# A change to a kernel

A Trainium2 kernel in Tile. Each change is traced through the code before it is run; then its result is given, and at the end why.

## The inputs

From the reference program:

~~~python
D_MODEL = 2048
BATCH = 1
SEQ = 256
DEPTH = 2
GRID_W = 64
POOL_WINDOWS = (2, 4, 8, 16)
POOL_GROUPS = 4
POOL_GROUP_W = D_MODEL // 16
POOL_W = POOL_GROUPS * POOL_GROUP_W
ATT_HEAD_DIM = 128
ATT_HEADS = (D_MODEL - POOL_W) // ATT_HEAD_DIM
ATT_KV_HEADS = 4
ATT_GROUP = ATT_HEADS // ATT_KV_HEADS
Q_W = ATT_HEADS * ATT_HEAD_DIM
KV_W = ATT_KV_HEADS * ATT_HEAD_DIM
Q_BLOCK = 128
ROPE_THETA = 10000.0
AB_IN_W = POOL_W + Q_W + 2 * KV_W
AB_OUT_W = POOL_W + Q_W
MLSTM_HEADS = 8
MLSTM_HEAD_DIM = D_MODEL // MLSTM_HEADS
MLSTM_W = MLSTM_HEADS * MLSTM_HEAD_DIM
MLSTM_CHUNK = 64
C_IN_W = 4 * MLSTM_W + 4 * MLSTM_HEADS
FORGET_BIAS = 3.0
D_FF = 5632
CONV_WIDTH = 3
NORM_EPS = 1e-6
kernel_name = "hybrid_pool_gqa_mlstm_convffn_encoder"
_drawn_inputs = setup_inputs
def setup_inputs(seed: int = 0) -> dict:
    key = jax.random.key(seed)
    ks = jax.random.split(key, 20)
    n_even = (DEPTH + 1) // 2
    n_odd = DEPTH // 2
    f32 = jnp.float32
    def dense(k, shape, fan_in):
        return jax.random.normal(k, shape, f32) * (fan_in ** -0.5)
    def gain(k, shape):
        return 1.0 + 0.02 * jax.random.normal(k, shape, f32)
    x = jax.random.normal(ks[0], (BATCH, SEQ, D_MODEL), f32)
    norm_mix = gain(ks[1], (DEPTH, D_MODEL))
    norm_ffn = gain(ks[2], (DEPTH, D_MODEL))
    w_in_ab = dense(ks[3], (n_even, D_MODEL, AB_IN_W), D_MODEL)
    pool_w = dense(ks[4], (n_even, POOL_GROUPS, POOL_GROUP_W, POOL_GROUP_W), POOL_GROUP_W)
    pool_scale = gain(ks[5], (n_even, POOL_W))
    q_norm = gain(ks[6], (n_even, ATT_HEAD_DIM))
    k_norm = gain(ks[7], (n_even, ATT_HEAD_DIM))
    w_out_ab = dense(ks[8], (n_even, AB_OUT_W, D_MODEL), AB_OUT_W)
    w_in_c = dense(ks[9], (n_odd, D_MODEL, C_IN_W), D_MODEL)
    gate_base = jnp.array([0.0, FORGET_BIAS, 0.0, FORGET_BIAS], f32)[None, :, None]
    b_gate_c = (gate_base + 0.1 * jax.random.normal(ks[10], (n_odd, 4, MLSTM_HEADS), f32)).reshape(
        n_odd, 4 * MLSTM_HEADS
    )
    h_norm_c = gain(ks[11], (n_odd, MLSTM_W))
    w_out_c = dense(ks[12], (n_odd, MLSTM_W, D_MODEL), MLSTM_W)
    w_up = dense(ks[13], (DEPTH, D_MODEL, 2 * D_FF), D_MODEL)
    conv_w = dense(ks[14], (DEPTH, CONV_WIDTH, 2 * D_FF), CONV_WIDTH)
    conv_b = 0.02 * jax.random.normal(ks[15], (DEPTH, 2 * D_FF), f32)
    w_down = dense(ks[16], (DEPTH, D_FF, D_MODEL), D_FF)
    return {
        "x": x,
        "norm_mix": norm_mix,
        "norm_ffn": norm_ffn,
        "w_in_ab": w_in_ab,
        "pool_w": pool_w,
        "pool_scale": pool_scale,
        "q_norm": q_norm,
        "k_norm": k_norm,
        "w_out_ab": w_out_ab,
        "w_in_c": w_in_c,
        "b_gate_c": b_gate_c,
        "h_norm_c": h_norm_c,
        "w_out_c": w_out_c,
        "w_up": w_up,
        "conv_w": conv_w,
        "conv_b": conv_b,
        "w_down": w_down,
    }
def setup_inputs(seed=0):
    import zlib
    import numpy as np
    out = dict(_drawn_inputs(seed))
    spreads = {}
    factors = {'pool_scale': 4.151,
     'q_norm': 8.0,
     'k_norm': 8.0,
     'h_norm_c': 23.05,
     'norm_ffn': 3.138,
     'conv_b': 3.208}
    for name, (base, spread) in spreads.items():
        noise = np.random.default_rng([zlib.crc32(name.encode()), seed]).standard_normal(out[name].shape)
        drawn = base * np.exp(spread * noise) if base else spread * noise
        out[name] = jnp.asarray(drawn.astype(out[name].dtype))
    for name, factor in factors.items():
        out[name] = (out[name] * factor).astype(out[name].dtype)
    return out
~~~

## The kernel

This version passes the check below. Parts that the changes do not touch are left out, as marked.

~~~python
from contextlib import ExitStack
import numpy as np
import concourse.bass as bass
import concourse.tile as tile
from concourse import mybir
from concourse._compat import with_exitstack
F32 = mybir.dt.float32
F32R = mybir.dt.float32r
AF = mybir.ActivationFunctionType
ALU = mybir.AluOpType
AX = mybir.AxisListType
PSUM = bass.MemoryType.PSUM
P = 128
D = 2048
S = 256
KT = D // P
# ... lines 17 to 19 left out
HD = 128
# ... lines 21 to 25 left out
MD = 256
DFF = 5632
FT = DFF // P
FCH = [4, 8, 8, 8, 8, 8]
CH = 8
NEG = -1.0e30
NGATE = 96 + 8
# ... lines 33 to 40 left out
C_PSC = C_CONV + 2 * 88 * 4
# ... lines 42 to 44 left out
A_COS = A_QN + 512
# ... lines 46 to 51 left out
class Stream:
# ... lines 53 to 55 left out
        self.w, self.hl = {}, {}
        self.n_load = self.n_split = self.at = 0
        self.more = None
        self.made, self.make, self.dpool = {}, make, dpool
# ... lines 60 to 64 left out
    def load(self, pieces=1):
# ... lines 66 to 69 left out
        if kind == "made":
            width = n = CH * P
            at = 0
            for part in src:
                part = self.made[part[0]][:, part[1] * 512 : part[2] * 512] if isinstance(part, tuple) else part
                to = at + part.shape[-1]
                self.nc.sync.dma_start(w[:, at:to], part)
                at = to
# ... lines 78 to 85 left out
        for step in self.make.pop(i, ()):
            self.make_step(*step)
    def made_tile(self, key):
        if key not in self.made:
            self.made[key] = self.dpool.tile([P, 2048], F32, tag=f"G{key}", name=f"G{key}")
        return self.made[key]
    def make_step(self, key, full, part, src):
        pin, sync, add = self.tc.keep_in_program_order, self.nc.sync, self.nc.gpsimd
        G = self.made_tile(key)
# ... lines 95 to 103 left out
        else:
            at = 1024 if part == 2 else 1536
# ... lines 106 to 121 left out
    def split(self, then=None):
# ... lines 123 to 125 left out
        hl = self.home(i, False).tile([P, 2, CH * P], F32R, tag="hl", name=f"hl{i}")
# ... lines 127 to 130 left out
        self.hl[i] = hl
# ... lines 132 to 141 left out
    def next(self):
        i = self.at
        self.ahead(i)
        self.at += 1
        return self.hl.pop(i)
class Weave:
# ... lines 148 to 150 left out
    def add(self, gen, delay=0.0):
        self.q.append([self.t + delay, gen])
# ... lines 153 to 171 left out
    def until(self, done):
        while not done():
            ran = False
            for e in sorted(self.q, key=lambda e: e[0]):
                self.t = max(self.t, e[0])
                ran = self._run(e)
                if ran:
                    break
            assert ran, "no task can run"
@with_exitstack
def trunk(ctx: ExitStack, tc: tile.TileContext, gx, xT, xn, call, catt, cml, weights, make, out):
    nc = tc.nc
    v, a, g, pe = nc.vector, nc.scalar, nc.gpsimd, nc.tensor
    def pool(name, bufs, **kw):
        return ctx.enter_context(tc.tile_pool(name=name, bufs=bufs, **kw))
# ... lines 187 to 189 left out
    wp = pool("wraw", 6)
    sp = pool("wsplit", 4)
    smp = pool("small", 2)
# ... lines 193 to 199 stand in the diff
    x = xp.tile([P, 2, D], F32, tag="x", name="x")
    made = pool("made", 1, space=bass.MemoryType.DRAM)
    st = Stream(tc, wp, sp, made, weights, make, 5, 2)
    gx0 = actp.tile([P, NG + 2 * S], F32, tag="B0", name="gx0")
    ctx.enter_context(tc.manual_schedule(engines={mybir.EngineType.PE}))
    first = ExitStack()
    first.enter_context(tc.manual_schedule(engines={
# ... lines 207 to 209 left out
    st.load(2)
    st.load(2)
    for i in range(2, 8):
        nc.sync.dma_start(a_x[:, 2 * i : 2 * i + 2, :], xT[:, 2 * i - 2 : 2 * i, :])
        st.n_load < 5 and st.load()
    wv = Weave()
    ident = cst[:, C_ID : C_ID + P]
    ones = cst[:, C_ONE : C_ONE + P]
    def gain(n, k):
        c = n * KT + k
# ... lines 220 to 222 left out
    def rsqrt(ss, n, scale, name):
        t = smp.tile([P, n], F32, tag=f"rv{n}", name=f"rv_{name}")
        v.tensor_scalar(t, ss, scale, EPS, ALU.mult, ALU.add)
# ... lines 226 to 230 left out
        v.tensor_scalar(e, e, -0.5, 1.5, ALU.mult, ALU.add)
        v.tensor_mul(e, e, y)
        return e
    mhalf = cp.tile([P, 8], F32, tag="mhalf", name="mhalf")
# ... lines 235 to 241 stand in the diff
        pe.matmul(wps[:, :256], warm[:, :P], warm, start=True, stop=True, skip_group_check=True)
    class Norm:
        def __init__(self, n):
            self.n = n
            self.xx = actp.tile([P, KT, 2, S], F32R, tag="A", name=f"xx{n}")
            self.ss = smp.tile([P, 2, NB], F32, tag="nss", name=f"nss{n}")
            self.blocks, self.R, self.rcol = 0, None, None
        def at(self, k):
            wv.until(lambda: self.blocks > k // 4)
            return self.xx[:, k]
        def add(self, b):
            self.squares(b)
# ... lines 254 to 260 stand in the diff
                        pe.transpose(tr[:, j, t * P : t * P + P], x[:, t, c : c + P], ident)
                for j in range(2):
                    self.parts(k + j, tr[:, j])
# ... lines 264 to 269 left out
        def high(self, j, src, gn):
            a.activation(self.xx[:, j, 0, :], src, AF.Copy, scale=gn)
        def low(self, j, src, gn):
            v.scalar_tensor_tensor(
                self.xx[:, j, 1, :], src, gn,
                self.xx[:, j, 0, :].bitcast(F32), ALU.mult, ALU.subtract)
        def squares(self, b):
            for t in range(2):
                sq = sm1.tile([P, 512], F32, tag="sq", name=f"sq{self.n}_{b}{t}")
                a.activation(sq, x[:, t, b * 512 : b * 512 + 512], AF.Square, accum_out=self.ss[:, t, b : b + 1])
        def finish(self):
            n = self.n
            yield from wv.wait(lambda: self.blocks == NB)
            s2 = smp.tile([P, 2], F32, tag="nsum", name=f"nsum{n}")
            v.tensor_reduce(s2, self.ss, AX.X, ALU.add)
            self.rcol = rsqrt(s2, 2, 1.0 / D, f"n{n}")
            yield 2.5
            if n % 2 == 0:
                rr = dram.tile([2, P], F32, tag="rr", name=f"rr{n}")
                g.dma_start(rr.rearrange("t p -> p t"), self.rcol)
                R = sm1.tile([P, S], F32, tag="R", name=f"R{n}")
                g.dma_start(R.rearrange("p (t q) -> p t q", t=2), rr.unsqueeze(0).to_broadcast([P, 2, P]))
                self.R = R
                return
            dg = sm1.tile([P, 2 * P + 16], F32, tag="dg", name=f"dg{n}")[:, : 2 * P]
            dg = dg.rearrange("p (t q) -> p t q", t=2)
# ... lines 296 to 302 stand in the diff
            self.R = R
    def stat_group(act, kts, name):
        ps = mmp.tile([P, 2, 2, S], F32, tag="mm", name=name)
        stat_part(ps, act, kts, True, True)
        return ps
    def stat_part(ps, act, kts, first, last):
        n = len(kts)
        hl = None
        for i, k in enumerate(kts):
            if i % 4 == 0:
                hl = st.next()
            src = act(k)
            c = (i % 4) * 2 * P
            for m in range(2):
                mm(ps[:, m].rearrange("p a b -> p (a b)"), hl[:, 0, c + m * P : c + m * P + P],
                   src.rearrange("p a b -> p (a b)"), first and i == 0, False)
            for m in range(2):
                mm(ps[:, m, 1, :], hl[:, 1, c + m * P : c + m * P + P], src[:, 0, :], False,
                   last and i == n - 1)
            wv.tick(0.645)
    def mov_part(ps, act, kts, first, last):
        n = len(kts)
        hl = None
        for i, k in enumerate(kts):
            if i % 2 == 0:
                hl = st.next()
# ... lines 329 to 336 left out
    def mov_group(act, name, width=512, before=None, after=None):
        ps = mmp.tile([P, 2, 512 if width > 256 else width], F32, tag="mm", name=name)
        per = CH * P // width
        hl = None
        for k in range(KT):
            if k % per == 0:
                before and before(k)
                hl = st.next()
# ... lines 345 to 350 left out
            for t, i, j in terms:
                first, last = k == 0 and (width > 256 or t == 0), k == KT - 1 and (width > 256 or t == 1)
# ... lines 353 to 363 left out
    def residual(ps, b, eng=None):
# ... lines 365 to 367 left out
    def out_proj(cat, norm, name, parts, ready):
        pss = [mmp.tile([P, 2, 512], F32, tag="mm", name=f"op{name}_{i}") for i in range(2)]
# ... lines 370 to 381 left out
    def attention_layer(norm, nxt):
        with ExitStack() as es:
# ... lines 384 to 390 left out
            def block(ps, ti, dst, name):
# ... lines 392 to 410 left out
                def scales():
                    s3 = ss.rearrange("p (t h) -> p t h", t=2)
                    rc = norm.rcol.unsqueeze(2).to_broadcast([P, 2, 4])
                    for _ in range(2):
# ... lines 415 to 420 left out
                if name == "k":
                    yield from wv.wait(lambda: norm.blocks == NB)
                    fin = norm.finish()
                    yield next(fin)
# ... lines 425 to 427 left out
                        r4 = rot[:, t, :].rearrange("p (h d) -> p h d", h=4)
                        v.tensor_mul(r4, r4, rq[:, 4 * t : 4 * t + 4].unsqueeze(2).to_broadcast([P, 4, P]))
                    yield 3.0
# ... lines 431 to 437 stand in the diff
                            pe.transpose(tr[:, h, t * P : t * P + P], rot[:, t, c : c + P], ident)
                    d = dst(h2)
                    a.copy(d[:, 0], tr)
                    v.tensor_sub(d[:, 1], tr, d[:, 0].bitcast(F32))
                    if rq is None:
                        rq = scales()
                    yield 0.6
                if name == "k":
                    yield from fin
                return rq
# ... lines 448 to 454 stand in the diff
                    mm(sc[:, t, :], q_h, kt[:, 0, kv, :], t == 0, False)
                    mm(sc[:, t, :], q_h, kt[:, 1, kv, :], False, False)
                    mm(sc[:, t, :], q_l, kt[:, 0, kv, :], False, t == 1)
                mx = smp.tile([P, 2], F32, tag="mx", name=f"mx{h}")
                v.tensor_reduce(mx, sc, AX.X, ALU.max)
                sl = rq[:, :, h % 4]
                v.scalar_tensor_tensor(mx, mx, -1.0, sl, ALU.mult, ALU.mult)
                pr = tp.tile([P, 2, S], F32, tag="pr", name=f"pr{h}")
                sm = smp.tile([P, 2], F32, tag="sm", name=f"sm{h}")
                for t in range(2):
                    a.activation(pr[:, t, :], sc[:, t, :], AF.Exp, bias=mx[:, t : t + 1], scale=sl[:, t : t + 1],
                                 accum_out=sm[:, t : t + 1])
                v.reciprocal(sm, sm)
                for t in range(2):
                    a.activation(pr[:, t, :], pr[:, t, :], AF.Copy, scale=sm[:, t : t + 1])
                if h % 2:
                    wv.free["qt"] += 1
# ... lines 472 to 478 stand in the diff
                pt = tp.tile([P, 2, 2, S], F32R, tag="pt", name=f"pt{h}")
                a.copy(pt[:, 0], tr)
                v.tensor_sub(pt[:, 1], tr, pt[:, 0].bitcast(F32))
# ... lines 482 to 488 stand in the diff
                    mm(ov[:, 0, :], v_h, pt[:, 0, s_, :], s_ == 0, False)
                    mm(ov[:, 0, :], v_h, pt[:, 1, s_, :], False, False)
                    mm(ov[:, 0, :], v_l, pt[:, 0, s_, :], False, s_ == 1)
                c = cat(4 + h)
                a.copy(c[:, 0, :], ov[:, 0, :])
                v.tensor_sub(c[:, 1, :], ov[:, 0, :], c[:, 0, :].bitcast(F32))
                done.add(h)
            def xx(k):
                return norm.xx[:, k]
            def ahead(k):
                if k + 3 < KT:
                    norm.parts(k + 2, a_x[:, k + 2])
                    norm.parts(k + 3, a_x[:, k + 3])
            def x_in(b):
                nc.sync.dma_start(x[:, :, b * 512 : b * 512 + 512], xn[:, :, b * 512 : b * 512 + 512])
            def squares(k):
                if k < 4:
                    x_in(k // 2 + 2)
                if 2 <= k < 10:
                    norm.squares(k // 2 - 1)
                if k == 8:
                    norm.blocks = NB
                if k == 10:
                    nc.sync.dma_start(cst[:, C_CONV:], call[:, C_CONV:])
            def tables(k):
# ... lines 514 to 518 left out
                if k == 14:
                    for i in range(4):
                        gn = kc[:, A_QN + i * P : A_QN + (i + 1) * P]
                        tr = kc[:, A_COS + (i % 2) * 2 * P : A_COS + (i % 2 + 1) * 2 * P]
# ... lines 523 to 528 left out
            def q_block(ps, qb, gap):
                yield from wv.wait(lambda: qb == 0 or f"q{qb - 1}" in done)
                qt = []
                def dst(i):
                    qt.append(tp.tile([P, 2, 2, S], F32R, tag="qt", name=f"qt{qb}{i}"))
# ... lines 534 to 541 left out
            def pool_group(ps, g2):
# ... lines 543 to 549 left out
                u = gather(tp, ps, f"pool{g2}")
                v.tensor_mul(u, u, bc(norm.R, 2))
                yield 0.6
                pad = tp.tile([P, 2, S + 16], F32, tag="q0", name=f"pad{g2}")
                for j in range(2):
                    gi = 2 * g2 + j
# ... lines 556 to 562 left out
                    while n < w:
                        nx = t1p.tile([P, S + 16], F32, tag=(f"w{j}", f"qt2{j}")[n.bit_length() % 2],
                                      name=f"w{gi}_{n}")
                        ln -= n
                        eng.tensor_add(nx[:, :ln], cur[:, :ln], cur[:, n : n + ln])
                        cur, n = nx, 2 * n
                    o = 8 - w // 2
                    eng.tensor_mul(pad[:, j, :S], cur[:, o : o + S], inv[:, gi])
# ... lines 571 to 577 stand in the diff
                    c = cat(2 * g2 + j)
                    scale = cst[:, C_PSC + 2 * g2 + j : C_PSC + 2 * g2 + j + 1]
                    a.activation(c[:, 0, :], py[:, j, :], AF.Copy, scale=scale)
                    v.scalar_tensor_tensor(c[:, 1, :], py[:, j, :], scale, c[:, 0, :].bitcast(F32),
                                           ALU.mult, ALU.subtract)
                done.add(f"pool{g2}")
# ... lines 584 to 586 left out
            norm.high(*srcs[0])
            def then(j):
                norm.low(*srcs[j])
                if j == 0:
                    norm.high(*srcs[1])
            st.split(then)
            st.sa = 1
            ps = mov_group(xx, "kproj", 512, ahead, tables)
            st.sa = 2
            first.close()
            catb.extend(actp.tile([P, 8, 2, S], F32R, tag=f"B{i}", name=f"cat{i}") for i in range(2))
            wv.add(k_block(ps))
            wv.tick(0.0)
            with tc.manual_schedule(engines={mybir.EngineType.SP}):
                ps = mov_group(xx, "qproj0", after=squares)
            wv.add(q_block(ps, 0, 5.5))
# ... lines 603 to 615 left out
            for g2 in range(2):
                wv.add(pool_group(stat_group(xx, list(range(KT)), f"pool{g2}"), g2))
            need = [set(range(8)), {"pool0", "pool1"}, set(range(8, 12))]
            def ready(i):
                wv.until(lambda: need[i] <= done)
            out_proj(cat, nxt, "0", ATT_PARTS, ready)
    def mlstm_layer(norm, nxt):
        with ExitStack() as es:
# ... lines 624 to 631 left out
            def xx(k):
                return norm.at(k)
            gd = es.enter_context(tc.tile_pool(name="ml_d", bufs=1, space=bass.MemoryType.DRAM)).tile(
                [40, S], F32, tag="gd", name="gd")
            gate = []
            def gates(ps):
                gn = t1p.tile([P, 2, P], F32, tag="arg", name="gn")
                g.memset(gn, 0.0)
                for t in range(2):
                    a.activation(gn[:, t].rearrange("p (c h) -> p c h", c=4)[:, :, :MH],
# ... lines 642 to 648 stand in the diff
                v.tensor_scalar_add(pre, tr, kc[:NGATE, M_BG : M_BG + 1])
                ra = t1p.tile([40, 4, S], F32, tag="og", name="rows_a")
                rb = t1p.tile([40, 4, S], F32, tag="at", name="rows_b")
# ... lines 652 to 655 left out
                a.activation(le, la, AF.Exp, scale=-1.0)
                a.activation(le, le, AF.Ln, bias=1.0)
                v.scalar_tensor_tensor(ll, f, 0.0, le, ALU.min, ALU.subtract)
# ... lines 659 to 661 left out
                v.tensor_tensor_scan(B[0:8], on[0:8], ll[0:8], 0.0, ALU.mult, ALU.add)
                v.tensor_tensor_scan(B[32:40, ::-1], on[32:40], ll[32:40, ::-1], 0.0, ALU.mult, ALU.add)
# ... lines 664 to 666 left out
                v.tensor_add(E, B, M)
                a.activation(E, E, AF.Exp, scale=-1.0)
                gr = kp.tile([40, S], F32, tag="gr", name="gr")
# ... lines 670 to 676 stand in the diff
                        mm(cols[:, j, t, :], src[:, t * P : t * P + P], ident[0:40, 0:40], n == 0, n == 3)
                        n += 1
                mc = kp.tile([P, 2, 8, 2, 2], F32, tag="mc", name="mc")
                for j in range(2):
                    for t in range(2):
                        for d in range(2):
                            v.tensor_copy(mc[:, j, :, t, d], cols[:, j, t, d * 32 : d * 32 + 8])
                gate.extend((gr, mc))
            def scaled(ps, name, scale):
                u = gather(tp, ps, name)
                v.scalar_tensor_tensor(u, u, scale, bc(norm.R, 2), ALU.mult, ALU.mult)
                r = tp.tile([P, 2, 2, S], F32R, tag=name[0] + "hl", name=f"hl_{name}")
# ... lines 689 to 697 left out
            def head(h, q, kk, vt, hh):
                yield from wv.wait(lambda: gate)
                gr, mc = gate
                G = t1p.tile([P, 2, S], F32, tag="G", name=f"G{h}")
                for d in range(2):
                    r = d * 32 + h
                    a.dma_start(G[:, d, :], gd[r : r + 1, :].to_broadcast([P, S]))
                arg = t1p.tile([P, 6 * P], F32, tag="arg", name=f"arg{h}")
                for (t, d, c, n, o), mk in zip(blocks, masks):
                    v.scalar_tensor_tensor(arg[:, o : o + n], G[:, d, c : c + n], mc[:, 0, h, t, d : d + 1],
# ... lines 708 to 714 stand in the diff
                        mm(qk[:, t, :], q_h, kk[:, 0, e, :], t == 0 and e == 0, False)
                        mm(qk[:, t, :], q_h, kk[:, 1, e, :], False, False)
                        mm(qk[:, t, :], q_l, kk[:, 0, e, :], False, t == 1 and e == 1)
                den = smp.tile([P, 4], F32, tag="den", name=f"den{h}")
                for i, (t, d, c, n, o) in enumerate(blocks):
                    v.scalar_tensor_tensor(arg[:, o : o + n], qk[:, t, c : c + n], 1.0, arg[:, o : o + n],
                                           ALU.mult, ALU.mult, accum_out=den[:, i : i + 1])
                r = smp.tile([P, 4], F32, tag="denr", name=f"denr{h}")
                v.scalar_tensor_tensor(r, den, -1.0, den, ALU.mult, ALU.max)
# ... lines 724 to 726 left out
                v.tensor_scalar_mul(A[:, 0, :], arg[:, P : 3 * P], r[:, 1:2])
                v.scalar_tensor_tensor(A[:, 0, 0:P], arg[:, 0:P], r[:, 0:1], A[:, 0, 0:P], ALU.mult, ALU.add)
                v.tensor_scalar_mul(A[:, 1, :], arg[:, 3 * P : 5 * P], r[:, 2:3])
# ... lines 730 to 736 stand in the diff
                at = t1p.tile([P, 2, 2, S], F32R, tag="at", name=f"at{h}")
# ... lines 738 to 744 stand in the diff
                        vh, vl = (vt[:, i, s_, hh * MD : hh * MD + MD] for i in range(2))
                        mm(av[:, t, :], a_h, vh, t == 0 and s_ == 0, False)
                        mm(av[:, t, :], a_h, vl, False, False)
                        mm(av[:, t, :], a_l, vh, False, t == 1 and s_ == 1)
                ss = smp.tile([P, 2], F32, tag="hss", name=f"hss{h}")
                hn = tp.tile([P, 2, MD], F32, tag="hn", name=f"hn{h}")
                for t in range(2):
                    a.activation(hn[:, t, :], av[:, t, :], AF.Square, accum_out=ss[:, t : t + 1])
                r = rsqrt(ss, 2, 1.0 / MD, f"h{h}")
                for t in range(2):
                    a.activation(hn[:, t, :], av[:, t, :], AF.Copy, scale=r[:, t : t + 1])
                hns[h] = hn
            def gated(ps, heads):
                og = t1p.tile([P, 2, len(heads) * MD], F32, tag="og", name=f"og{heads[0]}")
                for t in range(2):
                    a.activation(og[:, t, :], ps[:, t, :], AF.Exp, scale=nrcol[:, t : t + 1])
                yield 1.2
                for i, h in enumerate(heads):
                    o = og[:, :, i * MD : i * MD + MD]
                    v.tensor_scalar_add(o, o, 1.0)
                    for t in range(2):
                        tc.keep_in_program_order(v.reciprocal(o[:, t], o[:, t]))
                        yield 2.5
                    yield from wv.wait(lambda: h in hns)
# ... lines 769 to 775 stand in the diff
                    for e in range(2):
                        c = cat(2 * h + e)
                        gn = cst[:, C_HN + 2 * h + e : C_HN + 2 * h + e + 1]
                        a.activation(c[:, 0, :], tr[:, e, :], AF.Copy, scale=gn)
                        v.scalar_tensor_tensor(c[:, 1, :], tr[:, e, :], gn, c[:, 0, :].bitcast(F32),
                                               ALU.mult, ALU.subtract)
                    done.add(h)
            hns, done = {}, set()
            wv.add(norm.finish(), 6.0)
            for hp in range(MH // 2):
                vf = t1p.tile([P, 2, 512], F32, tag="vf", name=f"mvf{hp}")
                for c, n in ((0, MD + 32), (MD, MD)) if hp == 0 else ((0, 512),):
                    ps = mov_group(xx, f"mv{hp}_{c}", n)
                    if hp + c == 0:
                        wv.until(lambda: norm.rcol is not None)
                        wv.add(gates(ps))
                    n = min(n, 512 if hp else MD)
                    for t in range(2):
                        a.activation(vf[:, t, c : c + n], ps[:, t, :n], AF.Copy, scale=norm.rcol[:, t : t + 1])
# ... lines 795 to 809 left out
    def ffn_layer(layer, norm, nxt):
        with ExitStack() as es:
# ... lines 812 to 844 left out
            def sums():
                vv = actp.tile([P, 2, KT // 2, S], F32, tag="B1", name=f"v{layer}")
                for h in range(2):
# ... lines 848 to 858 left out
                    v.scalar_tensor_tensor(s2, s1, -1.0, a11, ALU.mult, ALU.subtract)
# ... lines 860 to 862 left out
                    for j in range(4):
                        hi, lo = (sx[:, j, 4 * h : 4 * h + 4, i, :] for i in range(2))
                        a.copy(hi, raw[:, j])
                        v.tensor_sub(lo, raw[:, j], hi.bitcast(F32))
                        yield 2.0
            def product(bank, act, w, c, first, last):
                (xh, xl), (wh, wl) = act, (w[:, j, c : c + 512] for j in range(2))
                mm(bank, xh, wh, first, False)
                mm(bank, xh, wl, False, False)
                mm(bank, xl, wh, False, last)
                wv.tick(0.68)
            def block_of(k, t):
# ... lines 875 to 934 stand in the diff
                            pe.transpose(tr[:, j, t * P : t * P + P], src[:, c : c + P], ident)
                    u = tp.tile([P, 2, S], F32, tag="tb", name=f"tb_{layer}_{f}")
                    a.copy(u, tr)
                    tail(u, f, gt, i0 + n)
                    yield 4.0
# ... lines 940 to 946 stand in the diff
                    ps = pss[i][:, : c1 - c0]
                    wh, wl = (hl[:, j, k % 2 * 512 + c0 : k % 2 * 512 + c1] for j in range(2))
                    xh, xl = (gt[:, k, j, t * P : t * P + P] for j in range(2))
# ... lines 950 to 952 left out
                for k in kts[:-2]:
                    if k % 2 == 0:
                        hl = st.next()
                    for i in range(2):
                        terms(i, k, hl)
                hl = st.next()
                for i, (t, c0, c1) in enumerate(parts):
                    for k in kts[-2:]:
                        terms(i, k, hl)
                    xs = x[:, t, b * 512 + c0 : b * 512 + c1]
                    v.tensor_add(xs, xs, pss[i][:, : c1 - c0])
                    nc.sync.dma_start(out[:, t, b * 512 + c0 : b * 512 + c1], xs)
            def down(c, gt, b):
                kts = list(range(FCH[c]))
                last = c == len(FCH) - 1
                if last and nxt is None and b == NB - 1:
                    down_end(gt, b, kts)
                    return
                ps = mmp.tile([P, 2, 512], F32, tag="mm", name=f"dn{layer}_{c}_{b}")
                for k in range(0, len(kts), 2):
                    mov_part(ps, lambda k: gt[:, k], kts[k : k + 2], k == 0, k == len(kts) - 2)
# ... lines 974 to 976 left out
                if last and nxt is None:
                    nc.sync.dma_start(out[:, :, b * 512 : b * 512 + 512], x[:, :, b * 512 : b * 512 + 512])
                elif last:
                    nxt.add(b)
                yield
            wv.add(norm.finish(), 4.0)
            sx = xsp.tile([P, 4, KT // 2, 2, P], F32R, tag="sx", name=f"sx{layer}")
            n0 = xsp.tile([P, 64], F32, tag="n0", name=f"n0_{layer}")[:, 0:1]
            def sums_ready():
                yield from wv.wait(lambda: norm.R is not None)
                v.tensor_scalar_mul(n0, norm.rcol[:, 0:1], -1.0)
                yield from sums()
# ... lines 989 to 994 stand in the diff
                return gts[c]
            for step in _ffn_plan(layer):
                kind, c = step[:2]
                key = step[:3]
                if key not in run:
# ... lines 1000 to 1006 stand in the diff
            st.la, st.sa, st.more = 5, 2, None
    norms = [Norm(0), None]
    norms[1] = Norm(1)
    attention_layer(norms[0], norms[1])
    norms.append(Norm(2))
    ffn_layer(0, norms[1], norms[2])
    norms.append(Norm(3))
# ... lines 1014 to 1021 left out
def _out_chunks(w, parts):
    t = w.reshape(KT, P, D)
# ... lines 1024 to 1026 left out
    return np.concatenate(out + [some(sum(parts, []), c) for c in range(1024, D, 512)])
def _att_chunks(w_in, w_out):
    pool_w, q_w = 512, HEADS * HD
    cols = [pool_w + q_w, pool_w, pool_w + q_w + 512, pool_w + 512, pool_w + 1024]
    a = [_mov(w_in[:, c : c + 512]) for c in cols]
    a += [_stat(w_in[:, c : c + 256], range(KT)) for c in (0, 256)]
    return np.concatenate(a), _out_chunks(w_out, ATT_PARTS)
def _ml_chunks(w_in, w_out):
    a = []
    for hp in range(MH // 2):
        c = 2 * D + hp * 512
        a.append(_mov(w_in[:, c : c + 512]) if hp else _stat(w_in[:, c + MD : c + 512], range(KT)))
        for h in (2 * hp, 2 * hp + 1):
            for part in (0, 1):
                c = part * D + h * MD
                a.append(_stat(w_in[:, c : c + 256], range(KT)))
        wo = w_in[:, 3 * D + hp * 512 : 3 * D + hp * 512 + 512]
        a.append(_mov(wo))
    return np.concatenate(a), _out_chunks(w_out, ML_PARTS)
def _up_chunks(w):
    t = w.reshape(KT // 4, 4, P, 2, FT, P)
    return np.ascontiguousarray(t.transpose(4, 0, 2, 1, 3, 5)).reshape(FT * (KT // 4), P, CH * P)
def _down_chunks(w):
    out, k0 = [], 0
    for n in FCH:
        rows = w[k0 * P : (k0 + n) * P]
        out += [_mov(rows[:, c : c + 512]) for c in range(0, D, 512)]
# ... lines 1054 to 1061 stand in the diff
    for c, n in enumerate(FCH):
        fill = [("n", c, i) for i in range(n) if not any(u[0] == c and u[1] == i // 4 for u in UNITS[layer])]
        if c:
            per = len(fill) // NB
            fill = sum(([*fill[per * b : per * b + per], ("d", c - 1, b)] for b in range(NB)), [])
            if c == 2 and any(u[:2] == (1, 1) for u in UNITS[layer]):
                fill = [fill[i] for i in (0, 2, 1, 4, 3, 6, 5, 7)]
        for e in fill:
# ... lines 1070 to 1077 stand in the diff
    plan = []
    for e, extra in zip(slots, here):
        plan += [e] + extra
    for b in range(NB):
        plan += [("d", len(FCH) - 1, b)] * (FCH[-1] // 2)
    return plan
def _quad_chunks(w, units):
    four, last = [], []
    for c, h, *_ in units:
        f = sum(FCH[:c]) + 4 * h
        t = w.reshape(KT // 2, 2, P, 2, FT, P)[:, :, :, :, f : f + 4]
        t = t.reshape(KT // 2, 2, P, 2, 2, 2, P).transpose(0, 1, 4, 2, 3, 5, 6).reshape(KT // 2, 2, 2, P, 512)
        b11, b12, b21, b22 = (t[:, k, n] for k in range(2) for n in range(2))
        four.append(np.concatenate([b11, b12, b22, b21], axis=2))
        last.append(np.concatenate([b21[0::2], b21[1::2]], axis=2))
    return [np.ascontiguousarray(np.stack(e)) for e in (four, last)]
def _ffn_order(layer, up, dn, four, last):
    pos, seq = {}, []
    m = KT // 2
    d0 = [sum(FCH[:c]) // 2 * NB for c in range(len(FCH))]
    for step in _ffn_plan(layer):
        kind, c, i = step
        n = pos.get(step, 0)
        pos[step] = n + 1
        if kind == "n":
            seq.append(up[(sum(FCH[:c]) + i) * 4 + n])
        elif kind == "d":
            seq.append(dn[d0[c] + i * (FCH[c] // 2) + n])
# ... lines 1106 to 1122 stand in the diff
            for p in range(KT // 2)]
def _make_steps(make, pairs, places):
    for (key, full, q), (at, gap) in zip(pairs, places):
        for part in range(4):
            make.setdefault(at + part * gap, []).append((key, full, part, q))
def _constants():
# ... lines 1129 to 1132 left out
    inv = (1.0 / (np.float32(THETA) ** (np.arange(0, half, 2, dtype=np.float32) / np.float32(half)))).astype(np.float32)
# ... lines 1134 to 1138 left out
    cs = np.stack([cos.reshape(2, P, HD), sin.reshape(2, P, HD)])
    cs = cs.transpose(2, 0, 1, 3).reshape(P, 512).astype(np.float32)
# ... lines 1141 to 1149 left out
def kernel(**inputs):
# ... lines 1151 to 1154 left out
    cs, invc, masks = _constants()
# ... lines 1156 to 1162 left out
        conv.append(np.stack(parts, axis=2).reshape(P, 88 * 4))
# ... lines 1164 to 1209 left out
    at = len(weights) + len(ml)
# ... lines 1211 to 1221 left out
~~~

## The check

Each version is built for the chip and then run in the instruction-level simulator with its race detector on. The run must end, and the outputs must be finite and agree with the reference within bounds. A version can fail by a data race, a semaphore race, a deadlock, NaN or inf, wrong values, a read of memory that it has not written, or a refusal by the build. The simulator fills memory that was never written with NaN and refuses most reads of bytes that still belong to an earlier tile. Tile gives a tile its slot at its first write; tiles of one tag take their slots in the order in which the code first writes them, while other ready work may be reordered; a deadlock over slots is found when the kernel is built.

## Change 1, to the kernel above

~~~diff
--- before.py
+++ after.py
@@ -193,7 +193,13 @@
     sm1 = pool("small1", 1)
     dram = pool("nd", 2, space=bass.MemoryType.DRAM)
     mmp = pool("mm", 2, space=PSUM)
-    psp = pool("ps", 4, space=PSUM)
+    psp = pool("ps", 1, space=PSUM)
+    turn = [0]
+    def pst(shape, dtype, name, bank=None):
+        if bank is None:
+            bank = turn[0] % 4
+            turn[0] += 1
+        return psp.tile(shape, dtype, tag=f"ps{bank}", name=name)
     cst = cp.tile([P, NC_ALL], F32, tag="call", name="cst")
     gcol = cp.tile([P, NG], F32, tag="gcol", name="gcol")
     a_x = actp.tile([P, KT, S], F32, tag="B1", name="xT")
@@ -235,7 +241,7 @@
     v.memset(mhalf, -0.5)
     warm = x[:, 0, 0:256]
     v.memset(warm, 0.0)
-    wps = psp.tile([P, 512], F32, tag="ps", name="wps")
+    wps = pst([P, 512], F32, name="wps")
     wact = smp.tile([P, 8], F32, tag="qss", name="wact")
     a.activation(wact, mhalf, AF.Copy)
     for i in range(WARM):
@@ -254,7 +260,7 @@
             wv.add(self.block(b), 3.0)
         def block(self, b):
             for k in (4 * b, 4 * b + 2):
-                tr = psp.tile([P, 2, S], F32, tag="ps", name=f"xt{self.n}_{k}")
+                tr = pst([P, 2, S], F32, name=f"xt{self.n}_{k}")
                 for j in range(2):
                     for t in range(2):
                         c = (k + j) * P
@@ -296,7 +302,7 @@
             for t in range(2):
                 v.tensor_scalar_mul(dg[:, t, :], ident, self.rcol[:, t : t + 1])
             yield 1.0
-            pr = psp.tile([P, 512], F32, tag="ps", name=f"npr{n}")
+            pr = pst([P, 512], F32, name=f"npr{n}")
             mm(pr[:, 0:S], ones, dg.rearrange("p a b -> p (a b)"), True, True)
             R = sm1.tile([P, S], F32, tag="R", name=f"R{n}")
             v.tensor_copy(R, pr[:, 0:S])
@@ -431,7 +437,7 @@
                 for h2 in range(2):
                     if name != "k":
                         yield from wv.take("qt")
-                    tr = psp.tile([P, 2, S], F32, tag="ps", name=f"tr_{name}{h2}")
+                    tr = pst([P, 2, S], F32, name=f"tr_{name}{h2}")
                     for h in range(2):
                         for t in range(2):
                             c = (2 * h2 + h) * P
@@ -448,7 +454,7 @@
             def head(h, qt, hh, kt, vt, rq):
                 yield from wv.take("pr")
                 kv = h // GROUP
-                sc = psp.tile([P, 2, S], F32, tag="ps", name=f"sc{h}")
+                sc = pst([P, 2, S], F32, name=f"sc{h}")
                 for t in range(2):
                     q_h = qt[:, 0, hh, t * P : t * P + P]
                     q_l = qt[:, 1, hh, t * P : t * P + P]
@@ -472,7 +478,7 @@
                 yield 5.5 if h < 7 else 6.5
                 yield from wv.take("pt")
                 wv.free["pr"] += 1
-                tr = psp.tile([P, 2, S], F32, tag="ps", name=f"ptr{h}")
+                tr = pst([P, 2, S], F32, name=f"ptr{h}")
                 for s_ in range(2):
                     for t in range(2):
                         pe.transpose(tr[:, s_, t * P : t * P + P], pr[:, t, s_ * P : s_ * P + P], ident)
@@ -482,7 +488,7 @@
                 yield 3.5
                 yield from wv.wait(lambda: "v" in done)
                 wv.free["pt"] += 1
-                ov = psp.tile([P, 2, S], F32, tag="ps", name=f"ov{h}")
+                ov = pst([P, 2, S], F32, name=f"ov{h}")
                 for s_ in range(2):
                     v_h = vt[:, 0, s_, kv * P : kv * P + P]
                     v_l = vt[:, 1, s_, kv * P : kv * P + P]
@@ -571,7 +577,7 @@
                     eng.tensor_sub(pad[:, j, :S], pad[:, j, :S], u[:, j, :])
                     yield 0.6
                 yield 5.0
-                py = psp.tile([P, 2, S], F32, tag="ps", name=f"py{g2}")
+                py = pst([P, 2, S], F32, name=f"py{g2}")
                 for j in range(2):
                     mm(py[:, j, :], pw[:, 2 * g2 + j, :], pad[:, j, :S], True, True)
                 for j in range(2):
@@ -642,7 +648,7 @@
                                  ps[:, t, MD : MD + 32].rearrange("p (c h) -> p c h", c=4),
                                  AF.Copy, scale=norm.rcol[:, t : t + 1])
                 yield 3.0
-                tr = psp.tile([P, S], F32, tag="ps", name="gtr")[:NGATE]
+                tr = pst([P, S], F32, name="gtr")[:NGATE]
                 for t in range(2):
                     pe.transpose(tr[:, t * P : t * P + P], gn[:, t, :NGATE], ident)
                 pre = kp.tile([NGATE, S], F32, tag="pre", name="pre")
@@ -670,7 +676,7 @@
                 v.tensor_copy(gr, gg)
                 a.dma_start(gd, gr)
                 yield 16.0
-                cols = psp.tile([P, 2, 2, 40], F32, tag="ps", name="cols")
+                cols = pst([P, 2, 2, 40], F32, name="cols")
                 n = 0
                 for j, src in enumerate((M, E)):
                     for t in range(2):
@@ -708,7 +714,7 @@
                                            mk, ALU.subtract, ALU.min)
                 a.activation(arg, arg, AF.Exp)
                 yield 5.5
-                qk = psp.tile([P, 2, S], F32, tag="ps", name=f"qk{h}")
+                qk = pst([P, 2, S], F32, name=f"qk{h}")
                 for t in range(2):
                     for e in range(2):
                         q_h, q_l = (q[:, i, e, t * P : t * P + P] for i in range(2))
@@ -730,7 +736,7 @@
                 v.scalar_tensor_tensor(A[:, 1, P:S], arg[:, 5 * P : 6 * P], r[:, 3:4], A[:, 1, P:S],
                                        ALU.mult, ALU.add)
                 yield 5.0
-                tr = psp.tile([P, 2, S], F32, tag="ps", name=f"atr{h}")
+                tr = pst([P, 2, S], F32, name=f"atr{h}")
                 for s_ in range(2):
                     for t in range(2):
                         pe.transpose(tr[:, s_, t * P : t * P + P], A[:, t, s_ * P : s_ * P + P], ident)
@@ -738,7 +744,7 @@
                 a.copy(at[:, 0], tr)
                 v.tensor_sub(at[:, 1], tr, at[:, 0].bitcast(F32))
                 yield 3.2
-                av = psp.tile([P, 2, MD], F32, tag="ps", name=f"av{h}")
+                av = pst([P, 2, MD], F32, name=f"av{h}")
                 for t in range(2):
                     for s_ in range(2):
                         a_h, a_l = (at[:, i, s_, t * P : t * P + P] for i in range(2))
@@ -769,7 +775,7 @@
                     hn = hns[h]
                     tc.keep_in_program_order(v.tensor_mul(hn, hn, o))
                     yield 4.5
-                    tr = psp.tile([P, 2, S], F32, tag="ps", name=f"htr{h}")
+                    tr = pst([P, 2, S], F32, name=f"htr{h}")
                     for e in range(2):
                         for t in range(2):
                             pe.transpose(tr[:, e, t * P : t * P + P], hn[:, t, e * P : e * P + P], ident)
@@ -875,60 +881,98 @@
                 return [norm.xx[:, k, j, t * P : t * P + P] for j in range(2)]
             def sum_of(j, p):
                 return [sx[:, j, p, i, :] for i in range(2)]
+            def part(j, name):
+                return cp1.tile([P, 512], F32, tag=f"c{j}", name=f"c{j}_{name}")
+            def bank(j, name):
+                return pst([P, 512], F32, name=f"p{j}_{name}", bank={1: 0, 5: 1, 6: 2, 4: 3}[j])
+            def first_sums(b1, b5, b6, name):
+                r1 = norm.rcol[:, 1:2]
+                c12, c21, c22 = (part(j, name) for j in (12, 21, 22))
+                a.activation(c12, b1, AF.Copy, scale=n0)
+                a.activation(c21, b1, AF.Copy, scale=r1)
+                a.activation(c22, b5, AF.Copy, scale=r1)
+                v.scalar_tensor_tensor(c12, b6, n0, c12, ALU.mult, ALU.add)
+                return c12, c21, c22
+            def last_sums(b4, b5, b6, c12, c21, c22):
+                r1 = norm.rcol[:, 1:2]
+                v.scalar_tensor_tensor(c21, b6, r1, c21, ALU.mult, ALU.add)
+                v.tensor_add(c22, c22, c21)
+                v.scalar_tensor_tensor(c21, b4, r1, c21, ALU.mult, ALU.subtract)
+                v.scalar_tensor_tensor(c12, b5, n0, c12, ALU.mult, ALU.add)
+            def ends(b1, fs, c, i0, c12, c21, c22, name):
+                c11 = part(11, name)
+                a.activation(c11, b1, AF.Copy, scale=norm.rcol[:, 0:1])
+                gt = g_of(c)
+                wv.add(finish(c12, c22, fs[2:], gt, i0 + 2, name), 3.0)
+                wv.add(finish(c11, c21, fs[:2], gt, i0, name), 11.0)
+            def own_turn():
+                wv.until(lambda: not late)
+                late.update((0, 2))
+            m = KT // 2
             def quads(fs, c, i0, name):
-                def bank(j):
-                    return psp.tile([P, 512], F32, tag="ps", name=f"p{j}_{name}")
-                def part(j):
-                    return cp1.tile([P, 512], F32, tag=f"c{j}", name=f"c{j}_{name}")
-                m = KT // 2
-                r0, r1 = norm.rcol[:, 0:1], norm.rcol[:, 1:2]
+                own_turn()
+                b1, b5, b6, b4 = (bank(j, name) for j in (1, 5, 6, 4))
                 for p in range(m):
-                    ends = p == 0, p == m - 1
-                    if p == 0:
-                        wv.until(lambda: not late)
-                        late.update((0, 2))
+                    first, last = p == 0, p == m - 1
                     hl = st.next()
-                    if p == 0:
-                        b1, b5 = bank(1), bank(5)
-                    product(b1, block_of(2 * p, 0), hl, 0, *ends)
-                    product(b5, sum_of(0, p), hl, 512, *ends)
+                    product(b1, block_of(2 * p, 0), hl, 0, first, last)
+                    product(b5, sum_of(0, p), hl, 512, first, last)
                     yield
                     hl = st.next()
-                    if p == 0:
-                        b6, b4 = bank(6), bank(4)
-                    product(b6, sum_of(1, p), hl, 0, *ends)
-                    product(b4, block_of(2 * p + 1, 1), hl, 512, *ends)
-                    if p == m - 1:
-                        c12, c21, c22 = part(12), part(21), part(22)
-                        a.activation(c12, b1, AF.Copy, scale=n0)
-                        a.activation(c21, b1, AF.Copy, scale=r1)
-                        a.activation(c22, b5, AF.Copy, scale=r1)
-                        v.scalar_tensor_tensor(c12, b6, n0, c12, ALU.mult, ALU.add)
+                    product(b6, sum_of(1, p), hl, 0, first, last)
+                    product(b4, block_of(2 * p + 1, 1), hl, 512, first, last)
+                    if last:
+                        cs = first_sums(b1, b5, b6, name)
                     yield
                 for p in range(m):
+                    last = p == m - 1
                     hl = st.next()
-                    product(b5, sum_of(3, p), hl, 512, False, p == m - 1)
-                    product(b6, sum_of(2, p), hl, 0, False, p == m - 1)
-                    if p == m - 1:
-                        v.scalar_tensor_tensor(c21, b6, r1, c21, ALU.mult, ALU.add)
-                        v.tensor_add(c22, c22, c21)
-                        v.scalar_tensor_tensor(c21, b4, r1, c21, ALU.mult, ALU.subtract)
-                        v.scalar_tensor_tensor(c12, b5, n0, c12, ALU.mult, ALU.add)
+                    product(b5, sum_of(3, p), hl, 512, False, last)
+                    product(b6, sum_of(2, p), hl, 0, False, last)
+                    if last:
+                        last_sums(b4, b5, b6, *cs)
                     yield
                     if p % 2:
                         hl = st.next()
                         for n in range(2):
                             product(b1, block_of(2 * (p - 1 + n) + 1, 0), hl, n * 512, False, p - 1 + n == m - 1)
-                        if p == m - 1:
-                            c11 = part(11)
-                            a.activation(c11, b1, AF.Copy, scale=r0)
-                            gt = g_of(c)
-                            wv.add(finish(c12, c22, fs[2:], gt, i0 + 2, name), 3.0)
-                            wv.add(finish(c11, c21, fs[:2], gt, i0, name), 11.0)
+                        if last:
+                            ends(b1, fs, c, i0, *cs, name)
                         yield
+            def made_quads(fs, c, i0, name):
+                b1, b5, b6 = (bank(j, name) for j in (1, 5, 6))
+                for p in range(m):
+                    first, last = p == 0, p == m - 1
+                    hl = st.next()
+                    product(b1, block_of(2 * p, 0), hl, 0, first, last)
+                    product(b5, sum_of(0, p), hl, 512, first, last)
+                    yield
+                    if p % 2:
+                        hl = st.next()
+                        for n in range(2):
+                            product(b6, sum_of(1, p - 1 + n), hl, n * 512, p - 1 + n == 0, p - 1 + n == m - 1)
+                        if last:
+                            own_turn()
+                            cs = first_sums(b1, b5, b6, name)
+                        yield
+                b4 = bank(4, name)
+                for p in range(m):
+                    first, last = p == 0, p == m - 1
+                    hl = st.next()
+                    product(b4, block_of(2 * p + 1, 1), hl, 0, first, last)
+                    product(b1, block_of(2 * p + 1, 0), hl, 512, False, last)
+                    if last:
+                        ends(b1, fs, c, i0, *cs, name)
+                    yield
+                    hl = st.next()
+                    product(b5, sum_of(3, p), hl, 512, False, last)
+                    product(b6, sum_of(2, p), hl, 0, False, last)
+                    if last:
+                        last_sums(b4, b5, b6, *cs)
+                    yield
             def finish(top, bottom, fs, gt, i0, name):
                 for n, f in enumerate(fs):
-                    tr = psp.tile([P, 2, S], F32, tag="ps", name=f"tr{layer}_{f}")
+                    tr = pst([P, 2, S], F32, name=f"tr{layer}_{f}", bank=3)
                     for j in range(2):
                         for t, src in enumerate((top, bottom)):
                             c = (2 * j + n) * P
@@ -940,7 +984,7 @@
                 late.discard(i0 % 4)
             def down_end(gt, b, kts):
                 parts = [(0, 0, 512), (1, 0, 512)]
-                pss = [psp.tile([P, 512], F32, tag="ps", name=f"end{i}") for i in range(2)]
+                pss = [pst([P, 512], F32, name=f"end{i}") for i in range(2)]
                 n = len(kts)
                 def terms(i, k, hl):
                     t, c0, c1 = parts[i]
@@ -989,6 +1033,7 @@
             wv.add(sums_ready(), 14.0)
             st.la, st.sa, st.more = 7, 3, (lp(f"fw{layer}", 1), lp(f"fh{layer}", 1), st.at + len(_ffn_plan(layer)))
             gts, run, late = {}, {}, set()
+            made = {u[:2] for u in UNITS[layer] if u[4]}
             def g_of(c):
                 if c not in gts:
                     gts[c] = actp.tile([P, 8, 2, S], F32R, tag=f"B{c % 2}", name=f"g{layer}_{c}")
@@ -1000,7 +1045,8 @@
                     f0 = sum(FCH[:c])
                     run[key] = (up(f0 + step[2], g_of(c), step[2]) if kind == "n" else
                                 down(c, gts[c], step[2]) if kind == "d" else
-                                quads([f0 + 4 * step[2] + j for j in range(4)], c, 4 * step[2], f"{layer}_{c}{step[2]}"))
+                                (quads, made_quads)[(c, step[2]) in made](
+                                    [f0 + 4 * step[2] + j for j in range(4)], c, 4 * step[2], f"{layer}_{c}{step[2]}"))
                 next(run[key], None)
             for e in run.values():
                 assert next(e, None) is None
@@ -1054,8 +1100,8 @@
         k0 += n
     return np.concatenate(out)
 UNITS = (
-    ((2, 1, 18, 57, 1), (3, 1, 64, 90, 1), (4, 1, 97, 141, 0), (5, 1, 148, 174, 1)),
-    ((1, 1, 17, 39, 2), (2, 1, 46, 67, 2), (3, 1, 74, 97, 2), (4, 1, 104, 128, 2), (5, 1, 135, 157, 2)),
+    ((2, 1, 18, 57, 1), (3, 1, 58, 88, 1), (4, 1, 95, 143, 0), (5, 1, 144, 174, 1)),
+    ((1, 1, 17, 41, 2), (2, 1, 42, 68, 2), (3, 1, 69, 98, 2), (4, 1, 99, 128, 2), (5, 1, 129, 157, 2)),
 )
 def _ffn_plan(layer):
     slots = []
@@ -1070,8 +1116,8 @@
             slots += [e] * (4 if e[0] == "n" else FCH[e[1]] // 2)
     here = [[] for _ in slots]
     m = KT // 2
-    for c, h, lo, hi, _ in UNITS[layer]:
-        one, two = 2 * m, m + m // 2
+    for c, h, lo, hi, made in UNITS[layer]:
+        one, two = (m + m // 2, 2 * m) if made else (2 * m, m + m // 2)
         step = (hi - lo - 3) / (one + two)
         for k in range(one + two):
             here[int(lo + k * step + (3 if k >= one else 0))].append(("s", c, h))
@@ -1106,17 +1152,22 @@
         else:
             u = [e[:2] for e in UNITS[layer]].index((c, i))
             made = UNITS[layer][u][4]
-            if n >= 2 * m and (n - 2 * m) % 3 == 2:
-                seq.append(last[u, (n - 2 * m) // 3])
-                continue
-            at = n // 2 if n < 2 * m else (n - 2 * m) // 3 * 2 + (n - 2 * m) % 3
-            q, key = four[u, at], f"{layer}{c}{i}_{at}"
-            if n >= 2 * m:
-                seq.append(("made", ((key, 1, 2), q[:, 1024:1536])) if made == 1 else ("left", q[:, 512:1536]))
-            elif n % 2:
-                seq.append(("made", ((key, 2, 4),)) if made else ("chain", q[:, 1024:2048]))
+            if made and n < m + m // 2:
+                p = n // 3 * 2 + n % 3
+                G = f"{layer}{c}{i}_"
+                seq.append(("made", ((f"{G}{p - 2}", 2, 3), (f"{G}{p - 1}", 2, 3))) if n % 3 == 2 else
+                           ("made", (four[u, p][:, 0:512], (f"{G}{p}", 0, 1))))
+            elif made:
+                p = (n - m - m // 2) // 2
+                q, G = four[u, p], f"{layer}{c}{i}_{p}"
+                seq.append(("made", ((G, 3, 4), q[:, 1536:2048])) if n % 2 == 0 else
+                           ("made", ((G, 1, 2), q[:, 1024:1536])) if made == 1 else ("left", q[:, 512:1536]))
+            elif n < 2 * m:
+                q = four[u, n // 2]
+                seq.append(("chain", q[:, 1024:2048]) if n % 2 else ("sum", q[:, 0:1024]))
             else:
-                seq.append(("made", (q[:, 0:512], (key, 0, 1))) if made else ("sum", q[:, 0:1024]))
+                n -= 2 * m
+                seq.append(last[u, n // 3] if n % 3 == 2 else ("left", four[u, n // 3 * 2 + n % 3][:, 512:1536]))
     return seq
 def _pairs(layer, four):
     return [(f"{layer}{c}{h}_{p}", made == 1, four[u, p]) for u, (c, h, _, _, made) in enumerate(UNITS[layer]) if made
~~~

### Trace

1. The diff in order.
   - Pool: `psp` goes from one tag with 4 bufs to tags `ps0`..`ps3` with one buf each. `pst` rotates `turn` unless `bank` is given.
   - `wps`, `xt`, `npr`, `tr_`, `sc`, `ptr`, `ov`, `py`, `gtr`, `cols`, `qk`, `atr`, `av`, `htr`, `end`: moved to `pst`, same shapes.
   - FFN units: helpers `part`, `bank` (b1→0, b5→1, b6→2, b4→3), `first_sums`, `last_sums`, `ends`, `own_turn`. `quads` is rewritten and `made_quads` is new.
   - `finish`: its `tr` is pinned to bank 3.
   - Dispatch: `made` selects `made_quads`.
   - `UNITS` spans, the plan's `one, two`, and the `_ffn_order` chunks all change.

2. Space and shape. Four tags with one bank each are 4 banks, as before. `[P, 512]` F32 and `[P, 2, S]` F32 are each 2 KiB, one bank. `mm` keeps its 2 slots of `[P, 2, 512]`, which is 4 banks. The total is 8 of 8.

3. Can the rotation deadlock outside the units? It is enough that each such tile has its last read written before its bank comes round again. `sc` is read by `tensor_reduce` and the two Exp activations before the next yield. `ptr` is read by `a.copy` and `v.tensor_sub`. `av` is read by Square and Copy with no yield between. `py`, `atr`, `qk`, `htr` and `xt` are alike. The `end` pair takes two consecutive banks. No other `pst` call falls between a tile's creation and its last printed read, except inside the units.

4. Chunk contents for `made_quads`, with m = 8. Phase one: for n = 0, 1 the chunk is `q[:, 0:512]` plus part 0:1 of G, feeding b1 at column 0 and b5 at 512, with p = 0, 1. For n = 2, p = 2, so it loads parts 2:3 of G0 and G1, for b6 at 0 and 512. For n = 11, p = 3*2+2 = 8, giving G6 and G7, which matches p = 7 in the generator. Phase two: n = 12 gives p = 0, (G,3,4) for b4 and `q[:, 1536:2048]` for b1. Where `made == 1`, n = 13 is (G,1,2) for b6 at 0 and `q[:, 1024:1536]` for b5 at 512. The old code fed b6 from G's third block and b4 from its fourth, so the columns agree. The count is 12 + 16 = 28 in both generator and plan. The lines placing the G writes are left out, so their lead is not judged.

5. Accumulation flags. b1: first at p = 0 of phase one, last at p = 7 of both phases. b5 likewise. b6 starts where `p - 1 + n == 0`. b4 starts and ends in phase two. `first_sums` reads b1, b5, b6 after their phase-one products and before the phase-two ones. Each group owns a whole bank, so no start flag clears another's bits.

6. Order at the end of a unit. Old `quads` at p = 7 wrote the four combining operations first, and queued both `finish` tasks after. New `quads` keeps that: `last_sums`, yield, then b1's products and `ends`. `made_quads` reverses it:
   - k = 26: products to b4 and b1, then `ends(...)`, which does `wv.add(finish(c12, c22, ...), 3.0)`, then `yield`;
   - k = 27: products to b5 and b6, then `last_sums(b4, b5, b6, *cs)`.
   Can `finish` be emitted between the two? Its first line makes `tr` in bank 3, then transposes `top` and `bottom`; it opens with no wait. `late` is only discarded by it. Only the 3.0 delay holds it back.

7. How much Weave time passes? Positions come from `int(lo + k * step + 3)`.
   - Layer 0 unit (2,1): step 36/28. k = 26 → 54, k = 27 → 55. Slot 55 runs between.
   - (3,1): step 27/28, 86 and 87. (5,1): 172 and 173.
   - Layer 1 (1,1): step 21/28, 39 and 40. (2,1): 66 and 67. (3,1): 96 and 97.
   Every one checked has one fill slot between.

8. What is slot 55? Layer 0, c = 0 has 4 "n" entries of 4 slots: 0..15. c = 1 has four rounds of two "n" and one "d": 4 + 4 + 2 = 10 slots, so 16..55. Slots 54 and 55 are `("d", 0, 3)`. One step is a `mov_part` of two k tiles; its tick lines are left out. Its work is 2 × 2 × 3 products of 512 columns if it follows the usual three terms, about 2.6 at 0.215 each.
   For layer 1 (1,1): c = 0 fills 0..15, c = 1 has four rounds of 4 + 2 = 6, so 16..39. Slot 40 is the first step of `("n", 2, 0)`, one up chunk of four k tiles. `stat_part` ticks 0.645 per tile, 2.58 in all; the body of `up` is left out, but one chunk per step is fixed by `up[(...) * 4 + n]`.

9. From `ends` at time T, `finish` is due at T + 3.0. After a fill slot of about 2.58, k = 27 begins. `product(b5, ...)` ends in `wv.tick(0.68)`: T + 3.26. The task is due there, before `product(b6, ...)` and before `last_sums`. The second tick gives T + 3.94, also before `last_sums`. The body of `tick` is left out, but running due tasks is what it is for.

10. What happens then? `finish` writes `pe.transpose(tr...)` with `tr` on tag `ps3`, one buf, still held by b4. b4's last accessor is `v.scalar_tensor_tensor(c21, b4, r1, c21, ...)` in `last_sums`, written later. That reads c21 after the operation with b6, which needs the final `product(b6, ...)`. That product is on the tensor engine behind the transpose, and `tc.manual_schedule(engines={mybir.EngineType.PE})` keeps this engine's written order. So the transpose waits for b4's release, the release waits for `last_sums`, and `last_sums` waits for a matmul behind the transpose. This is a closed cycle. The transpose would also have read c12 and c22 before their last terms, but it never gets its slot.

11. Remaining places. `own_turn` in `made_quads` stands before `first_sums` and before `b4 = bank(4, ...)`, so an earlier unit's `finish` tiles in bank 3 and its c tiles have been written out by then. At a new unit's start, banks 0 to 2 wait only for reads by the previous unit that are already written. These close.

12. Forecast. The decisive fault is `ends` queued before `last_sums`, with a 3.0 delay against about 3.3 to 3.9 of ticks, and bank 3 shared by b4 and `tr`. The cycle is found when the kernel is built, ahead of any wrong value. The remaining doubt lies in the unprinted tick and up/mov bodies: if less than 3.0 passes, the order holds and no other fault was found. A deadlock is expected.

Verdict before the run: it deadlocks (chance of passing: 24 in 100).

### Result

The version deadlocked.

~~~text
DeadlockException: Deadlock detected!
Tile tr0_18_4297 (needed by I-4298, InstMatmult from kernel.py::979) is waiting for a slot of tag 'ps3' of pool 'ps' (bufs=1); all of that tag's slots are held by p4_0_21_3627.
Tile hl168_4350 (needed by I-4351, InstTensorCopy from kernel.py::128) is waiting for a slot of tag 'hl' of pool 'wsplit' (bufs=4); all of that tag's slots are held by hl163_4239, hl165_4271, hl166_4291, hl167_4327.
Tile hl169_4389 (needed by I-4390, InstTensorCopy from kernel.py::128) is waiting for a slot of tag 'hl' of pool 'fh0' (bufs=1); all of that tag's slots are held by hl164_4257.
Tile w175_4441 (needed by I-4442, InstDMACopy from kernel.py::83) is waiting for a slot of tag 'w' of pool 'wraw' (bufs=6); all of that tag's slots are held by w168_4254, w169_4269, w170_4288, w171_4323, w172_4346, w173_4387.
Tile w181_4567 (needed by I-4568, InstDMACopy from kernel.py::83) is waiting for a slot of tag 'w' of pool 'fw0' (bufs=1); all of that tag's slots are held by w174_4429.
If the tiles on a line above must be live at the same time, raise bufs= for their tag or give some of them another tag.
  line 1268, in kernel: with tile.TileContext(nc, schedule_with_timeline_sim=True) as tc:
~~~

## Trying a fix

Steps 6 to 10 found it: `tr0_18` is the first tile of `finish(c12, c22, fs[2:], ...)` in layer 0's unit (2,1), and `p4_0_21` is that unit's b4, holding `ps3`. A repair must write `last_sums` before `ends` queues either task.

~~~diff
--- before.py
+++ after.py
@@ -962,6 +962,4 @@
                     product(b4, block_of(2 * p + 1, 1), hl, 0, first, last)
                     product(b1, block_of(2 * p + 1, 0), hl, 512, False, last)
-                    if last:
-                        ends(b1, fs, c, i0, *cs, name)
                     yield
                     hl = st.next()
@@ -970,4 +968,5 @@
                     if last:
                         last_sums(b4, b5, b6, *cs)
+                        ends(b1, fs, c, i0, *cs, name)
                     yield
             def finish(top, bottom, fs, gt, i0, name):
~~~

With `ends` after `last_sums`, no transpose into `ps3` is written before b4's last reader, and c12, c22 and c21 are complete. Chunk and tile counts stay. The finish tasks start one slot later; in layer 1, unit (1,1) ends after slot 40 and its `down` starts at slot 48, which leaves room. The main risk is the left-out placing of the G writes, which the deadlock may have hidden. Chance of passing: 83 in 100.

The patched version passed the check.

The run confirms that writing `last_sums` before `ends` removes the deadlock, and that the G writes, whose placing the forecast left open, pass too; the patched version was not run on a chip. It cures the fault and keeps the banks, `made_quads` and the spans. Both `finish` tasks and the copy of b1 into c11 come one step later. The printed `quads` needs no mending. The try's "must" is too strict: it is enough that `last_sums` is written before either task makes its first tile, so a wait at the head of `finish` would also serve.

## Why change 1 failed

The rule comes from the message and the code: when a tag has one slot, its holder's last read must not depend, through data or through an engine's kept order, on work that cannot run until the waiting tile has the slot. Before the change, `quads` wrote its four combining operations a step ahead of queuing the `finish` tasks, so no transpose could come between them. With that order back, c12 and c22 also have their last terms before `finish` reads them.

On a chip. The build stops while the instructions are being ordered, so no program exists and nothing reaches a chip.

The trace in hindsight. Steps 6 and 10 decided it. The positions in step 7 recount from `lo + k * step + 3` with 28 steps per unit, and slots 16 to 55 for c = 1 in layer 0 recount from the fill list.

Steps 8 and 9 rested on left-out lines: the ticks of `mov_part`, the body of `up` and `tick` itself, so 2.58 and 3.26 are estimates. The result settles that `finish` was written ahead of `last_sums`. Had it been written after b6's products, step 10's link through the final `product(b6, ...)` would not hold. A cycle that step 10 did not name would remain: `v.tensor_add(c22, c22, c21)` overwrites c22, so it waits for transposes of c22 already written, and b4's last read waits for that add, because it overwrites c21.

The patched version passed with the lines of steps 3, 4 and 11 unchanged, which bears them out for this check.

To carry over. When a reordered generator queues a delayed task that takes a one-slot tag, check that the last read of that slot's current holder, including a read left for after a `yield`, is written before the task can make its tile, or at least does not depend on work that the tile holds up. Queuing the task later or giving it a wait both secure that order; a delay alone does not.
